# A change to a kernel

A Trainium2 kernel in Tile. Each change is traced through the code before it is run; then its result is given, and at the end why.

## The reference

~~~python
import math
import jax, jax.numpy as jnp
from jax import lax
import numpy as np
D_MODEL = 1024
BATCH = 1
SEQ = 1024
DEPTH = 2
N_A_LAYERS = DEPTH // 2
N_B_LAYERS = DEPTH - N_A_LAYERS
A_HEADS = 16
A_HEAD_DIM = D_MODEL // A_HEADS
A_QKV_WIDTH = 3 * A_HEADS * A_HEAD_DIM
Q_BLOCK = 128
B_GROUPS = ((128, 1), (512, 4), (2048, 16))
B_N_GROUPS = len(B_GROUPS)
B_HEADS_PER_GROUP = 8
B_HEAD_DIM = 64
B_WINDOW_STEPS = 128
B_Q_WIDTH = B_N_GROUPS * B_HEADS_PER_GROUP * B_HEAD_DIM
B_OUT_WIDTH = B_HEADS_PER_GROUP * B_HEAD_DIM
B_KV_WIDTH = 2 * B_Q_WIDTH
ALIBI_TOTAL_HEADS = B_N_GROUPS * B_HEADS_PER_GROUP
D_FF = 2816
CONV_WIDTH = 3
RMS_EPS = 1e-6
kernel_name = "yoco_fox_dilated_convffn_hybrid"
def rms_norm(x, g):
    xf = x.astype(jnp.float32)
    y = xf * lax.rsqrt(jnp.mean(xf * xf, axis=-1, keepdims=True) + RMS_EPS)
    return (y * g.astype(jnp.float32)).astype(x.dtype)
def conv_ffn(h, w_up, conv_w, conv_b, w_down):
    u = h @ w_up
    c = u.shape[-1]
    u = lax.conv_general_dilated(
        u, conv_w[:, None, :].astype(u.dtype), window_strides=(1,),
        padding=[(CONV_WIDTH - 1, 0)],
        dimension_numbers=("NWC", "WIO", "NWC"),
        feature_group_count=c) + conv_b
    a, gate = jnp.split(u, 2, axis=-1)
    return (jax.nn.silu(gate) * a) @ w_down
def forgetting_attention(q, k, v, log_f):
    S = q.shape[1]
    dh = q.shape[-1]
    scale = dh ** -0.5
    c = jnp.cumsum(log_f.astype(jnp.float32), axis=1).transpose(0, 2, 1)
    outs = []
    for i in range(S // Q_BLOCK):
        q0 = i * Q_BLOCK
        q1 = q0 + Q_BLOCK
        s = jnp.einsum("bqhd,bkhd->bhqk", q[:, q0:q1], k[:, :q1]).astype(jnp.float32) * scale
        s = s + c[:, :, q0:q1, None] - c[:, :, None, :q1]
        causal = jnp.arange(q0, q1)[:, None] >= jnp.arange(q1)[None, :]
        p = jax.nn.softmax(jnp.where(causal, s, -jnp.inf), axis=-1)
        outs.append(jnp.einsum("bhqk,bkhd->bqhd", p.astype(v.dtype), v[:, :q1]))
    return jnp.concatenate(outs, axis=1)
def dilated_branch(q, k, v, dil, slopes):
    B, S, H, Dh = q.shape
    W = B_WINDOW_STEPS
    period = dil * W
    Sp = -(-S // period) * period
    nb = Sp // period
    pad = ((0, 0), (0, Sp - S), (0, 0), (0, 0))
    def blocks(t):
        return jnp.pad(t, pad).reshape(B, nb, W, dil, H, Dh)
    def with_prev(t):
        prev = jnp.pad(t, ((0, 0), (1, 0), (0, 0), (0, 0), (0, 0), (0, 0)))[:, :nb]
        return jnp.concatenate([prev, t], axis=2)
    qb = blocks(q)
    kk = with_prev(blocks(k))
    vv = with_prev(blocks(v))
    s = jnp.einsum("bnirhd,bnjrhd->bnrhij", qb, kk).astype(jnp.float32) * (Dh ** -0.5)
    qi = jnp.arange(W)[:, None]
    kj = jnp.arange(2 * W)[None, :]
    dist = qi + W - kj
    band = (dist >= 0) & (dist <= W)
    first = (jnp.arange(nb)[:, None, None] == 0) & (kj < W)[None]
    valid = band[None] & ~first
    bias = -slopes[:, None, None] * (dil * dist).astype(jnp.float32)
    s = jnp.where(valid[None, :, None, None], s + bias, -jnp.inf)
    m = jnp.max(s, axis=-1, keepdims=True)
    p = jnp.exp(s - m)
    l = jnp.sum(p, axis=-1, keepdims=True)
    o = jnp.einsum("bnrhij,bnjrhd->bnirhd", (p / l).astype(v.dtype), vv)
    lse = (m + jnp.log(l))[..., 0]
    o = o.reshape(B, Sp, H, Dh)[:, :S]
    lse = lse.transpose(0, 1, 4, 2, 3).reshape(B, Sp, H)[:, :S]
    return o, lse
def setup_inputs(seed: int = 0) -> dict:
    key = jax.random.key(seed)
    ks = jax.random.split(key, 16)
    f32 = jnp.float32
    def nrm(k, shape, fan_in):
        return jax.random.normal(k, shape, f32) * (fan_in ** -0.5)
    def gain(k, shape):
        return 1.0 + 0.05 * jax.random.normal(k, shape, f32)
    return {
        "x": jax.random.normal(ks[0], (BATCH, SEQ, D_MODEL), f32),
        "a_w_in": nrm(ks[1], (N_A_LAYERS, D_MODEL, A_QKV_WIDTH + A_HEADS), D_MODEL),
        "a_b_f": 2.0 + 0.1 * jax.random.normal(ks[2], (N_A_LAYERS, A_HEADS), f32),
        "a_w_out": nrm(ks[3], (N_A_LAYERS, A_HEADS * A_HEAD_DIM, D_MODEL), A_HEADS * A_HEAD_DIM),
        "b_w_q": nrm(ks[4], (N_B_LAYERS, D_MODEL, B_Q_WIDTH), D_MODEL),
        "b_w_out": nrm(ks[5], (N_B_LAYERS, B_OUT_WIDTH, D_MODEL), B_OUT_WIDTH),
        "kv_norm_g": gain(ks[6], (D_MODEL,)),
        "w_kv": nrm(ks[7], (D_MODEL, B_KV_WIDTH), D_MODEL),
        "mix_norm_g": gain(ks[8], (DEPTH, D_MODEL)),
        "ffn_norm_g": gain(ks[9], (DEPTH, D_MODEL)),
        "ffn_w_up": nrm(ks[10], (DEPTH, D_MODEL, 2 * D_FF), D_MODEL),
        "ffn_conv_w": nrm(ks[11], (DEPTH, CONV_WIDTH, 2 * D_FF), CONV_WIDTH),
        "ffn_conv_b": 0.02 * jax.random.normal(ks[12], (DEPTH, 2 * D_FF), f32),
        "ffn_w_down": nrm(ks[13], (DEPTH, D_FF, D_MODEL), D_FF),
        "final_norm_g": gain(ks[14], (D_MODEL,)),
    }
def reference(x, a_w_in, a_b_f, a_w_out, b_w_q, b_w_out, kv_norm_g, w_kv,
              mix_norm_g, ffn_norm_g, ffn_w_up, ffn_conv_w, ffn_conv_b, ffn_w_down,
              final_norm_g):
    B, S, D = x.shape
    slopes = jnp.exp2(-8.0 * jnp.arange(1, ALIBI_TOTAL_HEADS + 1, dtype=jnp.float32)
                      / ALIBI_TOTAL_HEADS).reshape(B_N_GROUPS, B_HEADS_PER_GROUP)
    kv = None
    for layer in range(DEPTH):
        if layer < N_A_LAYERS:
            h = rms_norm(x, mix_norm_g[layer])
            proj = h @ a_w_in[layer]
            qkv = proj[..., :A_QKV_WIDTH].reshape(B, S, 3, A_HEADS, A_HEAD_DIM)
            log_f = jax.nn.log_sigmoid(
                proj[..., A_QKV_WIDTH:].astype(jnp.float32) + a_b_f[layer].astype(jnp.float32))
            o = forgetting_attention(qkv[:, :, 0], qkv[:, :, 1], qkv[:, :, 2], log_f)
            x = x + o.reshape(B, S, A_HEADS * A_HEAD_DIM) @ a_w_out[layer]
        else:
            if kv is None:
                kv = (rms_norm(x, kv_norm_g) @ w_kv).reshape(
                    B, S, 2, B_N_GROUPS, B_HEADS_PER_GROUP, B_HEAD_DIM)
            bl = layer - N_A_LAYERS
            h = rms_norm(x, mix_norm_g[layer])
            q = (h @ b_w_q[bl]).reshape(B, S, B_N_GROUPS, B_HEADS_PER_GROUP, B_HEAD_DIM)
            outs, lses = [], []
            for g, (window, dil) in enumerate(B_GROUPS):
                o_g, lse_g = dilated_branch(q[:, :, g], kv[:, :, 0, g], kv[:, :, 1, g],
                                            dil, slopes[g])
                outs.append(o_g)
                lses.append(lse_g)
            alpha = jax.nn.softmax(jnp.stack(lses, axis=0), axis=0)
            o = jnp.sum(alpha[..., None].astype(outs[0].dtype) * jnp.stack(outs, axis=0), axis=0)
            x = x + o.reshape(B, S, B_OUT_WIDTH) @ b_w_out[bl]
        h = rms_norm(x, ffn_norm_g[layer])
        x = x + conv_ffn(h, ffn_w_up[layer], ffn_conv_w[layer], ffn_conv_b[layer],
                         ffn_w_down[layer])
    return rms_norm(x, final_norm_g)
_drawn_inputs = setup_inputs
def setup_inputs(seed=0):
    import zlib
    import numpy as np
    out = dict(_drawn_inputs(seed))
    spreads = {}
    factors = {'kv_norm_g': 3.212, 'ffn_conv_b': 2.865}
    for name, (base, spread) in spreads.items():
        noise = np.random.default_rng([zlib.crc32(name.encode()), seed]).standard_normal(out[name].shape)
        drawn = base * np.exp(spread * noise) if base else spread * noise
        out[name] = __import__('jax').numpy.asarray(drawn.astype(out[name].dtype))
    for name, factor in factors.items():
        out[name] = (out[name] * factor).astype(out[name].dtype)
    return out
~~~

## The kernel

This version passes the check below. Parts that the changes do not touch are left out, as marked.

~~~python
from contextlib import ExitStack, nullcontext
import concourse.bass as bass
import concourse.tile as tile
from concourse import mybir
from concourse.masks import make_identity
from concourse._compat import with_exitstack
F32 = mybir.dt.float32
F32R = mybir.dt.float32r
I32 = mybir.dt.int32
AF = mybir.ActivationFunctionType
ALU = mybir.AluOpType
PSUM = bass.MemoryType.PSUM
DRAM = bass.MemoryType.DRAM
P = 128
S = 1024
D = 1024
KD = D // P
KH = KD // 2
NB = S // P
H2 = 512
D_FF = 2816
NF = D_FF // P
EPS = 1e-6
BIG = 1.0e30
INIT = 3.0e38
A_HEADS = 16
DILS = (1, 4, 16)
NG = len(DILS)
HPG = 8
CHUNKS = (2,) * 9 + (4,)
RATIO_A = 1.0
RATIO_B = 1.5
def slope(g, h):
    return float(2.0 ** (-8.0 * (g * HPG + h + 1) / (NG * HPG)))
def half(hf):
    return slice(hf * H2, (hf + 1) * H2)
def halves(t):
    return t[:, half(0)], t[:, half(1)]
@with_exitstack
def trunk(ctx, tc, x, a_w_in, a_b_f, a_w_out, b_w_q, b_w_out, kv_norm_g, w_kv,
          mix_norm_g, ffn_norm_g, ffn_w_up, ffn_conv_w, ffn_conv_b, ffn_w_down,
          final_norm_g, out):
    nc = tc.nc
    x = x[0]
    out = out[0]
    def pool(stack, name, bufs=1, **kw):
        return stack.enter_context(tc.tile_pool(name=name, bufs=bufs, reuse_waits="tile", **kw))
    const = pool(ctx, "const")
    dram = pool(ctx, "dram", space=DRAM)
    wp = pool(ctx, "wp")
    yp = pool(ctx, "yp")
    pmm = pool(ctx, "pmm", bufs=2, space=PSUM)
    ident = const.tile([P, P], F32, name="ident")
    make_identity(nc, ident)
# ... lines 55 to 62 left out
    def load_half(src, nk, cols, gain=None):
        raw, wh, wl = (wp.tile([P, H2], dt, name=n, bufs=b)[:, :nk * cols].rearrange(
            "p (k c) -> p k c", k=nk)
            for n, dt, b in (("wraw", F32, 3), ("wh", F32R, 6), ("wl", F32R, 6)))
        nc.sync.dma_start(raw, src)
        if gain is not None:
            nc.gpsimd.tensor_tensor(out=raw, in0=raw,
                                    in1=gain.unsqueeze(2).to_broadcast([P, nk, cols]),
                                    op=ALU.mult)
        nc.scalar.copy(wh, raw)
        nc.vector.tensor_tensor(out=wl, in0=raw, in1=wh.bitcast(F32), op=ALU.subtract)
# ... lines 74 to 84 left out
    def mm3(ps, terms):
        n = len(terms)
        for i, ((ah, al), (bh, bl)) in enumerate(terms):
# ... lines 88 to 90 left out
            yield 3 * ps.shape[1]
    def project(ps, w, hf):
        sl = half(hf)
        yield from mm3(ps, [(w[k], (yh[:, k, sl], yl[:, k, sl])) for k in range(len(w))])
    def stream(tasks):
        w = None
        for i, (load, body) in enumerate(tasks):
            w = w or load()
            ahead = tasks[i + 1][0]() if i + 1 < len(tasks) else None
            yield from body(w)
# ... lines 101 to 115 left out
    def split(h, l, src):
        nc.scalar.copy(h, src)
        return nc.vector.tensor_tensor(out=l, in0=src, in1=h.bitcast(F32), op=ALU.subtract).ins
    def rstd(r, ms, t):
# ... lines 120 to 124 left out
        nc.vector.scalar_tensor_tensor(out=r, in0=t, scalar=1.5, in1=r,
                                       op0=ALU.add, op1=ALU.mult)
    def mean_sq(ms, ss):
        nc.vector.tensor_scalar(out=ms, in0=ss, scalar1=1.0 / D, scalar2=EPS,
                                op0=ALU.mult, op1=ALU.add)
    def square_sums(fp, xT, hf, ds):
        acc, free = halves(fp.tile([P, S], F32, name="ca" if hf else "cg"))
        sq = [half_tile(fp) for _ in range(2)]
        for d in ds:
            nc.scalar.activation(sq[d % 2] if d else acc, xT[:, d, half(hf)], AF.Square)
            if d:
                nc.vector.tensor_tensor(out=acc, in0=acc, in1=sq[d % 2], op=ALU.add)
        return acc, free
    def token_rstd(fp, ps, xT, hf, sums=None):
# ... lines 139 to 146 left out
    def feature_rstd(fp, psum, xT, hf, sums=None):
        rt, r, first = token_rstd(fp, psum(), xT, hf, sums)
        ps = psum()
        for b in range(4):
            ins = nc.tensor.transpose(ps[:, b * P:(b + 1) * P],
                                      rt[:, b:b + 1].to_broadcast([P, P]), ident)
        nc.scalar.copy(r, ps)
        return r, (first, ins.ins)
# ... lines 155 to 167 left out
        return fp.tile([P, H2], F32, name="u", bufs=4)
    def mid_tile(fp, name):
        return fp.tile([P, S], F32R, name=name, bufs=3)
    def norm_half(fp, psum, xT, gain, hf, raw):
        sl = half(hf)
        xg = gained(raw[KH:], xT, gain, range(KH, KD), sl)
        r, _ = feature_rstd(fp, psum, xT, hf)
        for k in range(KH):
            normed(raw[k], xT, gain, k, sl, r)
        for k in range(KH):
            nc.gpsimd.tensor_tensor(out=raw[KH + k], in0=xg[k], in1=r, op=ALU.mult)
        for d in range(KD):
            split(yh[:, d, sl], yl[:, d, sl], raw[d])
    def transposed_pv(ap, ptr, po, v, cells, groups):
# ... lines 182 to 185 left out
        for i, c in enumerate(flat):
            if c is not None:
                nc.tensor.transpose(tp[:, i * P:(i + 1) * P], c, ident)
            if runs and runs[-1][0] == (c is None):
                runs[-1][2] = (i + 1) * P
            else:
                runs.append([c is None, i * P, (i + 1) * P])
# ... lines 193 to 197 left out
        for i, (kb, col, _) in enumerate(groups):
            for hl in range(2):
                first, last = cells
                nc.tensor.matmul(po[:, col:col + 2 * P], v(kb),
                                 pt[:, hl, i * 2 * P:(i + 1) * 2 * P],
                                 start=(first and i == 0 and hl == 0),
                                 stop=(last and i == len(groups) - 1 and hl == 1))
        yield 1000 * len(groups)
    def softmax(t, sc_cuts, masks, nm, l, rl):
        for ci, ((sc, a, b), m) in enumerate(zip(sc_cuts, masks)):
            nc.vector.tensor_tensor_reduce(
                out=t[:, a:b], in0=sc, in1=m, scale=1.0,
                scalar=INIT if ci == 0 else nm[ci - 1], op0=ALU.add, op1=ALU.min,
# ... lines 211 to 217 left out
    def add_parts(dst, po, tmp, view=lambda t: t):
        nc.scalar.copy(tmp, po[64:P])
        nc.vector.tensor_tensor(out=dst, in0=view(po[0:64]), in1=view(tmp), op=ALU.add)
    w_in = a_w_in[0]
    def forget_gate(gp, w):
# ... lines 223 to 226 left out
        for hf in range(2):
            ps = pmm.tile([P, H2], F32, name="mm")
            yield from project(ps[:A_HEADS], w, hf)
            nc.scalar.activation(z[:, half(hf)], ps[:A_HEADS], AF.Identity, bias=b_f)
# ... lines 231 to 233 left out
        nc.vector.scalar_tensor_tensor(out=e, in0=z, scalar=0.0, in1=e,
                                       op0=ALU.min, op1=ALU.subtract)
        nc.vector.tensor_tensor_scan(out=z, data0=one, data1=e, initial=0.0,
                                     op0=ALU.mult, op1=ALU.add)
# ... lines 238 to 248 left out
    def head_tiles_a(hp, u):
        heads = []
        for j in range(2):
# ... lines 252 to 254 left out
            heads.append(t)
        return heads
    def project_q_a(heads, w):
        for hf in range(2):
            sl = half(hf)
            ps = pmm.tile([P, H2], F32, name="mm")
            yield from project(ps, w, hf)
            for j, (s1, s2, m1, m2) in enumerate(heads):
                pj = ps[64 * j:64 * j + 64]
                nc.scalar.activation(s1[0:64, sl], pj, AF.Copy, scale=-0.125)
                nc.vector.scalar_tensor_tensor(out=s1[64:P, sl], in0=pj, scalar=-0.125,
                                               in1=s1[0:64, sl].bitcast(F32),
                                               op0=ALU.mult, op1=ALU.subtract)
                nc.vector.tensor_copy(s2[0:64, sl], s1[0:64, sl])
    def project_k_a(heads, w):
        for hf in range(2):
            sl = half(hf)
            ps = pmm.tile([P, H2], F32, name="mm")
            yield from project(ps, w, hf)
# ... lines 274 to 277 left out
    def project_v_a(vs, hf, w):
        for b in range(4):
            ps = pmm.tile([P, H2], F32, name="mm")
            sl = slice((4 * hf + b) * P, (4 * hf + b + 1) * P)
            yield from mm3(ps[:, :2 * P],
# ... lines 283 to 286 left out
    def scores_a(ap, psc, head, qg):
        s1, s2, m1, m2 = head
        probs = []
        for i in (2 * qg, 2 * qg + 1):
# ... lines 291 to 300 left out
            for c0, c1 in cuts:
# ... lines 302 to 306 left out
                scs.append((sc[:, :c1 - c0], c0, c1))
                yield 2 * w
# ... lines 309 to 311 left out
            probs.append(t)
        return probs
    def attend_a(ap, ps_, u, heads, v, last):
        psc, ptr, pov = ps_
        def values(qg, j, probs, o):
            po = pov.tile([P, H2], F32, name="po")
            for kp in range(qg + 1):
                groups = []
                for kb in (2 * kp, 2 * kp + 1):
                    ks = slice(kb * P, (kb + 1) * P)
                    groups.append((kb, 0, [None if kb > 2 * qg + q else probs[q][:, ks]
                                           for q in range(2)]))
                yield from transposed_pv(ap, ptr, po, lambda kb: v[kb // 4][:, kb % 4, j],
# ... lines 325 to 331 left out
        for qg in range(4):
            o = ap.tile([P, 2 * P], F32, name="o", bufs=2)
            for j in range(2):
                probs = yield from scores_a(ap, psc, heads[j], qg)
                if waiting:
                    yield from values(*waiting)
                waiting = (qg, j, probs, o)
        yield from values(*waiting)
    wq, wkv = b_w_q[0], w_kv
    QW = NG * HPG * 64
    def by_residue(g, hf):
        d = DILS[g]
        n = S // d
        if d == 1:
            return (lambda t: t), (lambda t: t[:, half(hf)])
# ... lines 347 to 349 left out
    def in_order(g, t, m):
        d = DILS[g]
        if d == 1:
            return t[:, half(m)]
# ... lines 354 to 357 left out
    def project_v_b(vT, v, g, ptr, w, banks):
        for hf in range(2):
            src, dst = by_residue(g, hf)
            ps = banks(hf)
            yield from project(ps, w, hf)
            nc.scalar.copy(dst(vT), src(ps))
            yield 0
        for b4 in range(2):
            tp = ptr.tile([P, H2], F32, name="tp")
            for b in range(4):
                nc.tensor.transpose(tp[:, b * P:(b + 1) * P],
                                    vT[:, (4 * b4 + b) * P:(4 * b4 + b + 1) * P], ident)
            dst = v[:, 4 * b4:4 * b4 + 4]
            split(dst[:, :, :, 0:64], dst[:, :, :, 64:P],
                  tp.rearrange("p (b j d) -> p b j d", b=4, j=2))
    def project_q_b(heads, g, w, banks):
        for hf in range(2):
            src, dst = by_residue(g, hf)
            ps = banks(hf)
            yield from project(ps, w, hf)
            for j, (s1, m1, m2) in enumerate(heads):
                pj = src(ps[64 * j:64 * j + 64])
                nc.scalar.activation(dst(s1[0:64]), pj, AF.Copy, scale=-0.125)
                nc.vector.scalar_tensor_tensor(out=dst(s1[64:P]), in0=pj, scalar=-0.125,
                                               in1=dst(s1[0:64]).bitcast(F32),
                                               op0=ALU.mult, op1=ALU.subtract)
            yield 0
    def project_k_b(heads, g, w, banks):
        for hf in range(2):
            src, dst = by_residue(g, hf)
            ps = banks(hf)
            yield from project(ps, w, hf)
            for j, (s1, m1, m2) in enumerate(heads):
                split(dst(m1[0:64]), dst(m2[0:64]), src(ps[64 * j:64 * j + 64]))
            yield 0
# ... lines 393 to 395 left out
    def scores_b(ap, psc, p, g, j, head, nm, ls, m):
# ... lines 397 to 403 left out
        for b in range(4 * m, 4 * m + 4):
# ... lines 405 to 420 left out
            yield 4 * P
        return cell
    def attend_b(ap, ps_, p, g, heads, v, og, nm, ls, each_half):
        psc, ptr, pov = ps_
        def values(m, j, cell):
# ... lines 426 to 434 left out
            for bi, bank in enumerate(banks):
                groups = [(kb, (q - f) * P, [cell.get((kb, q)), cell.get((kb, q + 1))])
                          for kb, q in bank]
                yield from transposed_pv(ap, ptr, po, lambda kb: v[:, kb, j],
# ... lines 439 to 444 left out
        for m in range(2):
            for j in range(2):
                cell = yield from scores_b(ap, psc, p, g, j, heads[j], nm, ls, m)
                if waiting:
                    yield from values(*waiting)
                waiting = (m, j, cell)
        yield from values(*waiting)
    def merge_b(ap, psc, ls, os, hf):
        sl = half(hf)
        lt = []
        for g in range(NG):
            tp = psc.tile([P, H2], F32, name="sc")
            tpr = tp.rearrange("p (t r) -> p r t", r=DILS[g])
            blocks = [4 * hf + i for i in range(4)] if g == 0 else (
                [2 * i + hf for i in range(4)] if g == 1 else list(range(NB)))
            for i, b in enumerate(blocks):
                if i % 4 == 0:
                    lx = ap.tile([P, 4, 2, 64], F32, name="lx", bufs=2)
                    step = 2 if g == 1 else 1
                    src = ls[:, g, :, b:b + 4 * step - step + 1:step]
                    nc.scalar.copy(lx, src.rearrange("p j b -> p b j").unsqueeze(3)
                                   .to_broadcast([P, 4, 2, 64]))
                lb = lx[:, i % 4].rearrange("p j d -> p (j d)")
                if g == 0:
                    nc.tensor.transpose(tp[:, i * P:(i + 1) * P], lb, ident)
                elif g == 1:
                    nc.tensor.transpose(tpr[:, i], lb, ident)
                else:
                    for r in range(2):
                        nc.tensor.matmul(tpr[:, 2 * b + r], lb,
                                         ident[:, 64 * r + 32 * hf:64 * r + 32 * hf + 32],
                                         start=True, stop=True)
            lt.append(tp)
        mx = ap.tile([P, 4, 2, 64], F32, name="lx", bufs=2).rearrange("p b j d -> p (b j d)")
        e = [ap.tile([P, H2], F32, name=f"e{g}") for g in range(NG)]
        nc.scalar.copy(mx, lt[0])
        for g in (1, 2):
            nc.vector.tensor_tensor(out=mx, in0=lt[g], in1=mx, op=ALU.max)
        for g in range(NG):
            nc.vector.tensor_tensor(out=e[g], in0=lt[g], in1=mx, op=ALU.subtract)
            nc.scalar.activation(e[g], e[g], AF.Exp)
        nc.gpsimd.tensor_tensor(out=mx, in0=e[0], in1=e[1], op=ALU.add)
        nc.gpsimd.tensor_tensor(out=mx, in0=mx, in1=e[2], op=ALU.add)
        for i in range(4):
            c = slice(i * P, (i + 1) * P)
            nc.vector.reciprocal(mx[:, c], mx[:, c])
        for g in range(NG):
            eng = nc.gpsimd if g == 0 else nc.vector
            eng.tensor_tensor(out=e[g], in0=os[g][:, sl], in1=e[g], op=ALU.mult)
        nc.vector.tensor_tensor(out=e[1], in0=e[1], in1=e[2], op=ALU.add)
        nc.vector.tensor_tensor(out=e[0], in0=e[0], in1=e[1], op=ALU.add)
        nc.vector.tensor_tensor(out=e[0], in0=e[0], in1=mx, op=ALU.mult)
        return e[0]
    placed = []
    def emit_o(ap, k, c, o, last):
        sl = slice(c * 2 * P, (c + 1) * 2 * P)
        if last:
            split(yh[:, k, sl], yl[:, k, sl], o)
            placed.append((k, c))
# ... lines 504 to 508 left out
    def reload(xT, n):
        for hf in range(2):
            sl = half(hf)
# ... lines 512 to 516 left out
    def blocks_done(gen):
        d = 0
        for n in gen:
            if n == 0:
                yield d
                d += 1
    def out_proj(w_out, hf, xT):
        def body(d, w):
            ps = pmm.tile([P, H2], F32, name="mm")
            yield from project(ps, w, hf)
            nc.vector.tensor_tensor(out=xT[:, d, half(hf)], in0=ps, in1=xT[:, d, half(hf)],
                                    op=ALU.add)
            yield 0
        return stream([(lambda d=d: load_cols(w_out, d * P), lambda w, d=d: body(d, w))
                       for d in range(KD)])
    def sides(y3):
        lo, hi, t0, t1 = slice(0, KH), slice(KH, KD), half(0), half(1)
        res = {n: (yh[:, k, t], yl[:, k, t])
               for n, k, t in (("B11", lo, t0), ("T1", lo, t1), ("B21", hi, t0), ("B22", hi, t1))}
        for n in ("T2", "T3", "T4"):
            res[n] = tuple(y3.tile([P, KH, H2], F32R, name=n + p) for p in "hl")
        return res
    def first_half(fp, psum, xT, gain, B, raw):
        norm_half(fp, psum, xT, gain, 0, raw)
        for k in range(KH):
            nc.gpsimd.tensor_tensor(out=raw[KH + k], in0=raw[KH + k], in1=raw[k],
                                    op=ALU.subtract)
            for n, src in (("T2", raw[k]), ("T4", raw[KH + k])):
                nc.sync.dma_start(B[n][1][:, k].bitcast(F32), src)
    def second_half(fp, psum, xT, gain, B, raw, sums):
        sl = half(1)
        b11, diff = (B[n][1].bitcast(F32) for n in ("T2", "T4"))
        b12, b22 = raw[:KH], gained(raw[KH:], xT, gain, range(KH, KD), sl)
        r, steps = feature_rstd(fp, psum, xT, 1, sums)
        def part(n, k, src):
            return split(B[n][0][:, k], B[n][1][:, k], src)
        for k in range(KH):
            normed(b12[k], xT, gain, k, sl, r)
        for k in range(KH):
            t1 = half_tile(fp)
            nc.vector.tensor_tensor(out=t1, in0=b12[k], in1=b11[:, k], op=ALU.subtract)
            part("T1", k, t1)
        t3 = b12
        for k in range(KH):
            with tc.issue_after(done) if k else nullcontext():
                nc.gpsimd.tensor_tensor(out=b22[k], in0=b22[k], in1=r, op=ALU.mult)
            done = nc.gpsimd.tensor_tensor(out=t3[k], in0=b22[k], in1=b12[k],
                                           op=ALU.subtract).ins
        for k in range(KH):
            t2 = half_tile(fp)
            nc.vector.tensor_tensor(out=t2, in0=t3[k], in1=b11[:, k], op=ALU.add)
            last = part("T2", k, t2)
        with tc.issue_after(last):
            for k in range(KH):
                part("T3", k, t3[k])
        with tc.issue_after(done):
            for k in range(KH):
                t4 = half_tile(fp)
                nc.gpsimd.tensor_tensor(out=t4, in0=diff[:, k], in1=t3[k], op=ALU.subtract)
                with tc.issue_after(last):
                    part("T4", k, t4)
        with tc.issue_after(last):
            for k in range(KH):
                part("B22", k, b22[k])
        return steps
    LOAD, PREP, SPLIT = 6, 5, 3
    def ffn(l, xT, fp, psu, y3, B, norm):
        cw = conv[l]
        wu = ffn_w_up[l].rearrange("(k p) c -> p k c", p=P)
        wd = ffn_w_down[l].rearrange("(f p) d -> p f d", p=P)
        mids = {}
        def blocks(t):
            return t.rearrange("p (k c) -> p k c", c=P)
        def tap(c, fb, hf):
            u = half_tile(fp)
            a = hf * H2
            nc.scalar.activation(u, c[:, half(hf)], AF.Identity, bias=cw[:, 3, fb:fb + 1],
                                 scale=cw[:, 2, fb:fb + 1])
            for i in (1, 2):
                t = max(a, i)
                nc.vector.scalar_tensor_tensor(out=u[:, t - a:], in0=c[:, t - i:a + H2 - i],
                                               scalar=cw[:, 2 - i, fb:fb + 1], in1=u[:, t - a:],
                                               op0=ALU.mult, op1=ALU.add)
            return u
        def hl():
# ... lines 602 to 607 stand in the diff
                    block, half_ = n[1], int(n[2]) - 1
                    if f != 1:
                        raw[n] = (wp.tile([P, H2], F32, name="wraw", bufs=3) if block == "1" else
                                  fp.tile([P, H2], F32, name="fraw", bufs=2))
                    else:
                        if block not in pairs:
                            pairs[block] = mid_tile(fp, "mh" if block == "1" else "ml")
                        raw[n] = halves(pairs[block].bitcast(F32))[half_]
                    fb = f if block == "1" else NF + f
                    nc.sync.dma_start(blocks(raw[n]), wu[:, half_ * KH:half_ * KH + KH,
                                                         fb * P:(fb + 1) * P])
            def prep(n):
                w[n] = hl()
                def combine(dst, a, b, op):
                    nc.gpsimd.tensor_tensor(out=raw[dst], in0=raw[a], in1=raw[b], op=op)
                if n == "S1":
                    raw[n] = fp.tile([P, H2], F32, name="sraw", bufs=2)
# ... lines 625 to 632 stand in the diff
                elif n == "S3":
                    raw[n] = raw["A21"]
                    combine(n, "A11", "A21", ALU.subtract)
            def part(n):
                split(*w[n], raw[n])
            def product(n, bn, bank, start):
                if start:
                    ps[bank] = psu.tile([P, H2], F32, name="up")
                (ah, al), (bh, bl) = w[n], B[bn]
                for k in range(KH):
                    c = slice(k * P, (k + 1) * P)
                    for i, (a, b) in enumerate(((ah, bh), (ah, bl), (al, bh))):
                        nc.tensor.matmul(ps[bank], a[:, c], b[:, k],
                                         start=(start and k == 0 and i == 0),
                                         stop=(k == KH - 1 and i == 2),
                                         skip_group_check=True)
            def tile_of(n):
# ... lines 650 to 660 stand in the diff
            def middle(hf):
                if f not in mids:
                    if f < NF - 1:
                        mids[f] = [mid_tile(fp, n) for n in ("mh", "ml")]
                    else:
                        m = y3.tile([P, KH, H2], F32R, name="T2h").rearrange("p k t -> p (k t)")
                        mids[f] = [m[:, :S], m[:, S:]]
# ... lines 668 to 694 stand in the diff
        def down_step(f0, nf, c0, hfs):
            cols = H2 // nf
            w = []
            def prep():
                w.extend(hl())
                w.append(wp.tile([P, H2], F32, name="wraw", bufs=3))
                nc.sync.dma_start(w[2].rearrange("p (f d) -> p f d", f=nf),
                                  wd[:, f0:f0 + nf, c0:c0 + cols])
            def use():
                for d in range(c0 // P, (c0 + cols) // P):
                    for hf in hfs:
                        sl = half(hf)
                        ps = (pmm.tile([P, H2], F32, name="mm") if len(hfs) > 1 else
                              psu.tile([P, H2], F32, name="up"))
                        terms = []
                        for i in range(nf):
                            c = slice(i * cols + d * P - c0, i * cols + d * P - c0 + P)
                            mh, ml = mids[f0 + i]
                            terms.append(((w[0][:, c], w[1][:, c]), (mh[:, sl], ml[:, sl])))
                        run(mm3(ps, terms))
                        nc.vector.tensor_tensor(out=xT[:, d, sl], in0=ps, in1=xT[:, d, sl],
                                                op=ALU.add)
            return lambda: None, prep, lambda: split(*w), use
        first = [up_steps(f) for f in range(2)]
        steps = [first[f][i] for i0, i1 in ((0, 2), (2, 3), (3, 7)) for f in range(2)
                 for i in range(i0, i1)]
        done = 2
        f0 = 0
        for nf in CHUNKS:
            ahead = f0 + nf + 1 if f0 + nf + CHUNKS[-1] < NF else NF if f0 + nf == NF else f0 + nf + 1
            while done < min(ahead, NF):
                steps += up_steps(done)
                done += 1
            if f0 + nf < NF:
                steps += [down_step(f0, nf, c, (0, 1)) for c in range(0, D, H2 // nf)]
            else:
                for hf in range(2):
                    steps += [down_step(f0, nf, c, (hf,)) for c in range(0, D, H2 // nf)]
            f0 += nf
        n = len(steps)
        for i in range(-LOAD, n):
            if i == 0:
                first, second = norm()
            if 0 <= i + SPLIT < n:
                steps[i + SPLIT][2]()
            if 0 <= i + PREP < n:
                steps[i + PREP][1]()
            if i + LOAD < n:
                steps[i + LOAD][0]()
            if 1 <= i <= 3:
                with tc.issue_after(first if i == 1 else second):
                    steps[i][3]()
            elif i >= 0:
                steps[i][3]()
            if i in (n - 1 - D * CHUNKS[-1] // H2, n - 1):
                yield int(i == n - 1)
    def finish(fp, psum, y3, xT, hf):
        rt, _, _ = token_rstd(fp, psum(), xT, hf)
        if hf == 0:
            finish.gain = g = y3.tile([P, KH, H2], F32R, name="T4h").bitcast(F32) \
                .rearrange("p k t -> p (k t)")[:, :D]
            nc.sync.dma_start(g, final_norm_g.rearrange("(o d) -> o d", o=1).to_broadcast([P, D]))
        for b in range(4):
            tb = 4 * hf + b
            xn = y3.tile([P, KH, H2], F32R, name=("T3h", "T3l")[b % 2]).bitcast(F32) \
                .rearrange("p k t -> p (k t)")[:, :D]
            for h2 in range(2):
                tp = psum()
                for k in range(4):
                    nc.tensor.transpose(tp[:, k * P:(k + 1) * P],
                                        xT[:, 4 * h2 + k, tb * P:(tb + 1) * P], ident)
                nc.vector.scalar_tensor_tensor(out=xn[:, half(h2)], in0=tp, scalar=rt[:, b:b + 1],
                                               in1=finish.gain[:, half(h2)],
                                               op0=ALU.mult, op1=ALU.mult)
            nc.sync.dma_start(out[tb * P:(tb + 1) * P, :], xn)
    conv = [None, None]
    right = ExitStack()
    with ExitStack() as st:
        psc = pool(st, "psc", bufs=3, space=PSUM)
        ptr = pool(st, "ptr", bufs=2, space=PSUM)
        pov = pool(st, "pov", space=PSUM)
        ps_ = (psc, ptr, pov)
        hp_r = pool(right, "heads_ar", side="right")
        vp = pool(st, "va")
        NP = A_HEADS // 2
        heads, vals = {}, {}
        def tasks_a(u):
            def q(w):
                heads[u] = head_tiles_a(hp_l if u % 2 else hp_r, u)
                yield from project_q_a(heads[u], w)
            def v(uu, hf, w):
                vals[uu, hf] = [vp.tile([P, 4, 2, P], F32R, name="v", bufs=6) for _ in range(2)]
                yield from project_v_a(vals[uu, hf], hf, w)
            def lv(uu):
                return load_cols(w_in, 2 * D + uu * 2 * P, cols=2 * P)
            def end(w):
                yield None
            ts = [(lambda: load_cols(w_in, u * P), q),
# ... lines 793 to 795 left out
            elif u < NP - 1:
                uu, hf = (u + 1) // 2, (u + 1) % 2
                ts.append((lambda: lv(uu), lambda w: v(uu, hf, w)))
            return ts + [(lambda: True, end)]
        with ExitStack() as s0:
            p0 = pool(s0, "first")
            xins = []
            g0 = p0.tile([P, D], F32, name="g0")
            for tb in range(NB):
                xin = p0.tile([P, D], F32, name="xin", bufs=NB)
                xins.append(xin)
                nc.sync.dma_start(xin, x[tb * P:(tb + 1) * P, :])
                if tb == 0:
# ... lines 809 to 817 left out
                for hd in range(2):
                    tp = psc.tile([P, H2], F32, name="sc")
                    for k in range(4):
                        kk = 4 * hd + k
                        nc.tensor.transpose(tp[:, k * P:(k + 1) * P],
                                            y[:, kk * P:(kk + 1) * P], ident)
                    sl = (slice(None), slice(4 * hd, 4 * hd + 4), slice(tb * P, (tb + 1) * P))
                    split(yh[sl], yl[sl], tp.rearrange("p (k t) -> p k t", k=4))
            gp = pool(s0, "gate")
# ... lines 827 to 833 left out
            for tb, xin in enumerate(xins):
                for hd in range(2):
                    tp = ptr.tile([P, H2], F32, name="tp")
                    for k in range(4):
                        kk = 4 * hd + k
                        nc.tensor.transpose(tp[:, k * P:(k + 1) * P],
                                            xin[:, kk * P:(kk + 1) * P], ident)
                    xo = p0.tile([P, 4, P], F32, name="xo", bufs=2)
                    nc.scalar.copy(xo, tp.rearrange("p (k t) -> p k t", k=4))
                    nc.sync.dma_start(x_sp[4 * hd:4 * hd + 4, :, tb * P:(tb + 1) * P]
# ... lines 844 to 850 left out
            nc.tensor.transpose(tp[:, :40], rows, ident[:40, :40])
            nc.vector.tensor_copy(gains, tp[:, :40])
            g_mix = [gains[:, 0:8], gains[:, 8:16]]
            g_ffn = [gains[:, 16:24], gains[:, 24:32]]
            g_kv = gains[:, 32:40]
            for l in range(2):
# ... lines 857 to 864 left out
                for w in range(4):
                    nc.tensor.transpose(tp[:, w * 2 * NF:(w + 1) * 2 * NF], crow[:, w],
                                        ident[:2 * NF, :2 * NF])
                nc.vector.tensor_copy(taps, tp[:, :8 * NF].rearrange("p (w f) -> p w f", w=4))
            nc.sync.dma_start(conv_sp, taps)
        hp_l = pool(st, "heads_al")
        ap = pool(st, "attn_a")
        causal = ap.tile([P, H2], F32, name="causal")
        nc.gpsimd.memset(causal, 0.0)
        nc.gpsimd.affine_select(out=causal, in_=causal, compare_op=ALU.is_ge, fill=BIG,
                                base=H2 - P, pattern=[[-1, H2]], channel_multiplier=1)
        for u in range(NP):
            if u == NP - 1:
                right.close()
                xT = pool(right, "xA", side="right").tile([P, KD, S], F32, name="xT")
                reload(xT, u)
                filler = out_proj(a_w_out[0], 0, xT)
            v = [vals[u // 2, hf][u % 2] for hf in range(2)]
            weave(attend_a(ap, ps_, u, heads[u], v, u == NP - 1), filler, RATIO_A,
                  lambda: u < NP - 1 or (u, 1) in placed)
    def after_mixer(st, l, w_out, xT):
        fp = pool(st, f"ffn{l}")
        y3 = pool(st, f"y3{l}")
        B = sides(y3)
        psu = pool(st, f"psu{l}", bufs=6, space=PSUM)
        def mm():
            return pmm.tile([P, H2], F32, name="mm")
        raw = [h for _ in range(2) for n in ("mh", "ml")
               for h in halves(mid_tile(fp, n).bitcast(F32))]
        first_half(fp, lambda: psu.tile([P, H2], F32, name="up"), xT, g_ffn[l], B, raw)
        sums = square_sums(fp, xT, 1, blocks_done(out_proj(w_out, 1, xT)))
        for hf in ffn(l, xT, fp, psu, y3, B,
                      lambda: second_half(fp, mm, xT, g_ffn[l], B, raw, sums)):
            yield hf, fp, mm, y3
    with ExitStack() as st:
        for hf, fp, mm, y3 in after_mixer(st, 0, a_w_out[0], xT):
            for d in range(KD):
                nc.sync.dma_start(x_sp[d][:, half(hf)], xT[:, d, half(hf)])
            raws = [y3.tile([P, KH, H2], F32R, name=("T3", "T4")[hf] + p).bitcast(F32)
                    for p in "hl"]
            raw = [t[:, k] for t in raws for k in range(KH)]
            norm_half(fp, mm, xT, None, hf, raw)
    taps = const.tile([P, 4, 2 * NF], F32, name="conv")
    nc.sync.dma_start(taps, conv[1])
    conv[1] = taps
    with ExitStack() as st:
        psc = pool(st, "pscb", bufs=3, space=PSUM)
        ptr = pool(st, "ptrb", bufs=2, space=PSUM)
        pov = pool(st, "povb", space=PSUM)
        ps_ = (psc, ptr, pov)
        right.close()
        hp_r = pool(right, "heads_br", side="right")
        vtp = pool(right, "vtb", side="right")
        ap = pool(st, "attn_b")
        hp_l = pool(st, "heads_bl")
        dist_i = ap.tile([P, 2 * P], F32, name="bias", bufs=2).bitcast(I32)
        nc.gpsimd.iota(dist_i, pattern=[[-1, 2 * P]], base=P, channel_multiplier=1)
# ... lines 922 to 932 left out
        def tasks_b(i):
            p, g = units[i]
            base = (g * HPG + 2 * p) * 64
            def banks(n):
                def bank(hf):
                    if i == 0 and n + hf in (1, 2):
                        return psc.tile([P, H2], F32, name="sc")
                    return pmm.tile([P, H2], F32, name="mm")
                return bank
            def v(w):
                vT = vtp.tile([P, S], F32, name="vT")
                vals[i] = ap.tile([P, NB, 2, P], F32R, name="v", bufs=2)
                yield from project_v_b(vT, vals[i], g, ptr, w, banks(0))
            def q(w):
# ... lines 947 to 949 left out
                yield from project_q_b(heads[i], g, w, banks(1))
            def k(w):
                yield from project_k_b(heads[i], g, w, banks(2))
            def by_halves(ws):
                parts = [f(w) for f, w in zip((v, q, k), ws)]
                for part in parts:
                    for c in part:
                        yield c
                        if c == 0:
                            break
                for part in parts:
                    yield from part
            def end(w):
                yield None
# ... lines 964 to 972 left out
        for i, (p, g) in enumerate(units):
# ... lines 974 to 977 left out
            def lse(sl):
                nc.scalar.activation(ls[sl], ls[sl], AF.Ln)
                nc.vector.tensor_tensor(out=ls[sl], in0=ls[sl], in1=nm[sl], op=ALU.subtract)
# ... lines 981 to 984 left out
            def each_half(m):
# ... lines 986 to 990 left out
                elif g == 0 and m == 1:
# ... lines 992 to 1002 left out
    with ExitStack() as st:
        for hf, fp, mm, y3 in after_mixer(st, 1, b_w_out[0], xT):
            finish(fp, mm, y3, xT, hf)
# ... lines 1006 to 1010 left out
def kernel(**inputs):
# ... lines 1012 to 1017 left out
    for name in _INS:
        a = _np.ascontiguousarray(inputs[name])
        arrays[f"in_{name}_dram"] = a
        args.append(nc.dram_tensor(f"in_{name}_dram", a.shape, mybir.dt.from_np(a.dtype),
                                   kind="ExternalInput").ap())
    for i, (shape, dtype) in enumerate(_OUTS):
        dt = mybir.dt.from_np(_np.dtype(dtype))
        args.append(nc.dram_tensor(f"out_{i}_dram", shape, dt, kind="ExternalOutput").ap())
# ... lines 1026 to 1029 left out
~~~

## The check

Each version is built for the chip and then run in the instruction-level simulator with its race detector on. The run must end, and the outputs must be finite and agree with the reference within bounds. A version can fail by a data race, a semaphore race, a deadlock, NaN or inf, wrong values, a read of memory that it has not written, or a refusal by the build. The simulator fills memory that was never written with NaN and refuses most reads of bytes that still belong to an earlier tile. Tile gives a tile its slot at its first write; tiles of one tag take their slots in the order in which the code first writes them, while other ready work may be reordered; a deadlock over slots is found when the kernel is built. The race detector takes semaphore waits and drains, with what follows from them, as order. Queue order serves between TensorE's matmuls and transposes, except in the row-tile case below; on another engine it does not order a compute instruction's write after an earlier compute instruction's read, whatever the distance. It also counts as data races, when nothing orders them, two engines on one PSUM bank and 32-partition quadrant, reads included; two matmuls from different row tiles of one tiling mode into one bank and quadrant; and two Pool instructions in which different Q7 cores both read or both write the same 16 partitions, the cores being counted from each operand's start partition. A wait on an engine's compute instruction covers its earlier compute instructions. Most reads of SBUF or PSUM bytes last written under another tensor's name are refused, padding included.

## Change 1, to the kernel above

~~~diff
--- before.py
+++ after.py
@@ -602,6 +602,7 @@
             return [wp.tile([P, H2], F32R, name=n, bufs=6) for n in ("wh", "wl")]
         def up(f):
             raw, w, t, ps = {}, {}, {}, {}
+            begun = set()
             pairs = {}
             def load(*names):
                 for n in names:
@@ -625,8 +626,11 @@
                     combine(n, "A21", "A22", ALU.add)
                 elif n == "S4":
                     raw[n] = raw["A12"]
-                    combine(n, "A12", "A11", ALU.add)
-                    combine(n, n, "S1", ALU.subtract)
+                    if "S2" in raw:
+                        combine(n, "A12", "S2", ALU.subtract)
+                    else:
+                        combine(n, "A12", "A11", ALU.add)
+                        combine(n, n, "S1", ALU.subtract)
                 elif n == "S2":
                     raw[n] = raw["S1"]
                     combine(n, "S1", "A11", ALU.subtract)
@@ -650,11 +654,13 @@
                 if n not in t:
                     t[n] = fp.tile([P, S], F32, name=n)
                 return halves(t[n])
-            def snap(n, hf, bank):
-                nc.scalar.copy(tile_of(n)[hf], ps[bank])
-            def add(n, hf, bank, n1, hf1):
-                nc.vector.tensor_tensor(out=tile_of(n)[hf], in0=ps[bank], in1=tile_of(n1)[hf1],
-                                        op=ALU.add)
+            def put(n, hf, bank):
+                dst = tile_of(n)[hf]
+                if (n, hf) in begun:
+                    nc.vector.tensor_tensor(out=dst, in0=ps[bank], in1=dst, op=ALU.add)
+                else:
+                    nc.scalar.copy(dst, ps[bank])
+                begun.add((n, hf))
             def gate(hf):
                 t["gate", hf] = u = tap(t["cg"], NF + f, hf)
                 nc.scalar.activation(u, u, AF.Silu)
@@ -668,27 +674,35 @@
                 u = tap(t["ca"], f, hf)
                 nc.vector.tensor_tensor(out=u, in0=u, in1=t["gate", hf], op=ALU.mult)
                 split(*(m[:, half(hf)] for m in mids[f]), u)
-            def c11():
-                snap("cg", 0, "X")
-                add("ca", 0, "Q", "cg", 0)
+            def first_sums():
+                put("cg", 0, "X")
+                nc.vector.tensor_tensor(out=tile_of("ca")[0], in0=ps["Q"], in1=tile_of("cg")[0],
+                                        op=ALU.add)
+                begun.remove(("cg", 0))
+                put("cg", 1, "Z")
             none = lambda: None
-            return [
+            order = [
                 (lambda: load("A11"), "A11",
                  lambda: product("A11", "B11", "X", True)),
                 (lambda: load("A12"), "A12",
-                 lambda: (product("A12", "B21", "Q", True), f != 1 and c11())),
+                 lambda: product("A12", "B21", "Q", True)),
                 (lambda: load("A21", "A22"), "S1",
-                 lambda: (product("S1", "T1", "Z", True), f != 1 and snap("cg", 1, "Z"))),
+                 lambda: (product("S1", "T1", "Z", True), f != 1 and first_sums())),
                 (none, "S4",
-                 lambda: (f == 1 and (c11(), snap("cg", 1, "Z")), product("S4", "B22", "Z", False), snap("ca", 1, "Z"))),
+                 lambda: (f == 1 and first_sums(),
+                          product("S4", "B22", "Z", False), put("ca", 1, "Z"),
+                          f > 1 and middle(1))),
                 (none, "S2",
-                 lambda: (product("S2", "T2", "X", False), add("ca", 1, "X", "ca", 1))),
+                 lambda: (product("S2", "T2", "X", False), put("ca", 1, "X"))),
                 (none, "S3",
-                 lambda: (product("S3", "T3", "X", False), add("cg", 1, "X", "cg", 1))),
+                 lambda: (product("S3", "T3", "X", False), put("cg", 1, "X"))),
                 (none, "A22",
-                 lambda: (product("A22", "T4", "X", False), snap("cg", 0, "X"),
-                          gate(0), middle(0), gate(1), middle(1))),
-            ], prep, part
+                 lambda: (product("A22", "T4", "X", False), put("cg", 0, "X"),
+                          gate(0), middle(0), gate(1), f < 2 and middle(1))),
+            ]
+            if f > 1:
+                order.append(order.pop(3))
+            return order, prep, part
         def up_steps(f):
             steps, prep, part = up(f)
             return [(ld, lambda n=n: prep(n), lambda n=n: part(n), use) for ld, n, use in steps]
~~~

### Trace

1. The diff, hunk by hunk.
 - `begun = set()` in `up`: Python state per f, no buffer.
 - `prep("S4")`: two forms, writing in place into `raw["A12"]` (tag `wraw`, 3 slots) and reading `raw["S2"]` (tag `sraw`, 2 slots) in the new one.
 - `snap` and `add` become `put`: the first call copies from PSUM, later ones add PSUM onto tile `ca` or `cg`.
 - `c11` becomes `first_sums`: writes `cg` half 0, `ca` half 0 and `cg` half 1 from banks X, Q and Z.
 - The list becomes `order`; for f > 1 `order.append(order.pop(3))` moves S4 to the end, and `middle(1)` moves with it.

2. Algebra of the banks, f > 1. The uses run A11, A12, S1, S2, S3, A22, S4.
 - X = A11·B11 and Q = A12·B21, then Z = S1·T1.
 - `first_sums` makes cg0 = X, ca0 = Q + cg0, removes ("cg", 0) from `begun`, and makes cg1 = Z.
 - S2 adds to X; `put("ca", 1, "X")` finds no entry and copies. S3 adds to X; `put("cg", 1, "X")` adds onto cg1.
 - A22 adds to X; `put("cg", 0, "X")` copies, because the entry was removed.
 - S4 adds to Z, which then holds S1·T1 + S4·B22; `put("ca", 1, "Z")` adds that onto ca1.
 The four outputs are the same sums as before, provided the weights are the named ones.

3. f = 0 and f = 1. The list keeps S4 at index 3, so its prep precedes that of S2, `"S2" in raw` is false, and the old two combines run. For f = 0, `first_sums` moves from the A12 use to the S1 use; X gets no further product until S2, so the values hold. For f = 1, `first_sums` still opens the S4 use. The diff adds `f < 2 and middle(1)` at A22. These two trips keep their results.

4. PSUM. Does the longer life of Z break accumulation? `start` is true only for product S1 on Z, and each of X, Q and Z is its own `psu` tile `[P, H2]` of F32, which is 2048 bytes, one bank. The Trainium skill (PSUM) says the first matmul clears the written bits of its bank and quadrants only, so X's later products do not touch Z's bits. The ScalarE copy of Z in between neither sets nor clears bits. S4·B22 therefore adds onto S1·T1. The `up` tag has 6 slots against 3 per f, so two f fit.

5. Operands of `put`: `in0=ps[bank]` is the only PSUM input, `in1=dst` is SBUF fp32 and equals the output in place, elementwise at the same addresses. This is a form of the removed `add`, legal for VectorE.

6. Slots of `wraw`. Does A12 living until S4's split starve the tag? Let up f occupy steps s to s+6. In one trip i the code runs split of i+3, prep of i+5, load of i+6, then the use. A11's last reader is prep S3 (step s+4, trip s-1). A12's last reader is split S4 (step s+6, trip s+3).
 - Another up follows: A11' loads at trip s+1 and A12' at s+2, so A12, A11' and A12' fill 3 slots.
 - Down steps follow: down s+7 takes a slot at trip s+2. At trip s+3 the split of S4 frees A12 before the prep of s+8.
 Every request is met by an accessor earlier in the code, so no cycle forms here.

7. Slots of `fraw`: A22's split is now at step s+5, trip s+2; the next A21' and A22' load at trip s+3 at the earliest. `sraw`: S2's tile is read by prep S4 at trip s+1, and the next S1' prep for a following up is at trip s+4. Both fit in 2 slots. Tile `u` has 4: gate(0), middle(0), gate(1), middle(1) are four tiles in order.

8. In-place weights. Which raw tiles are overwritten by a later prep, and is the earlier name already split? `part` is `split(*w[n], raw[n])`, and it reads whatever the tile holds at that point in the code. Prep of step t runs at trip t-5; split of step t runs at trip t-3, and within a trip split comes before prep. So an in-place successor must stand at least two steps behind the name it overwrites.
 - A12 to S4: index 1 to 6, five steps; A12 is split at trip s-2, S4 is prepared at s+1. Safe.
 - A21 to S3: A21 is never split under its own name. S1's prep, which reads it through the A21 + A22 combine, is at s-3; S3's prep is at s-1. Safe.
 - S1 to S2: `raw[n] = raw["S1"]` then `combine(n, "S1", "A11", ALU.subtract)`.

9. S1 to S2 run by hand, f = 2. The interleaved f = 0 and 1 take steps 0 to 13, so s = 14; S1 is step 16 and S2 is step 17.
 - Trip 11: `prep("S1")` writes A21 + A22 into the sraw tile.
 - Trip 12: `prep("S2")` writes S1 - A11 into the same tile.
 - Trip 13: step 16 is split: `part("S1")` copies the tile into `wh` and `wl`. It now holds S2.
 - Trip 14: step 17 is split from the same bytes, giving S2 again.
 In the old order S2 was step 18: its prep was also at trip 13, after the split in that trip. Moving S4 from between them removed that one-step margin.

10. Does Tile's dependency tracking repair this? It follows the order in which the code issues the accesses. The split of S1 is traced after the write of S2, so it becomes a read after that write and is ordered behind it. No access is unordered, no byte is unwritten, and the tile is alive. The result is simply the wrong operand.

11. Middle and last trips. Every f from 2 to 21 uses one contiguous list from `up_steps(f)`, so S1 and S2 are adjacent in each. For f = 21, `mids` takes tag `T2h` at `middle(0)`, in the A22 use, after product S2 has read B's T2; the order there holds. The S1 fault is present for 20 of 22 feature blocks in both layers.

12. Size of the fault. Z becomes (S1 - A11)·T1 rather than S1·T1, so second-half `ca` and `cg` each lose A11·(B12 - B11), a term of the size of an ordinary projection. It passes through the convolution and SiLU into `middle`, finite, and into all of the second half's tokens. Tap overlap leaves the first half untouched in the first FFN. The error is far from rounding.

13. Weighing. Banks, slots and operands close on printed lines. The only fault found is that S2's prep overwrites S1's raw tile one trip before S1 is split, certain on every schedule because it is set by code order. The forecast is a run that builds, finishes without a race, and gives finite outputs that miss the reference.

Verdict before the run: it gives wrong values (chance of passing: 3 in 100).

### Result

The version gave wrong values.

~~~text
output 0 (1, 1024, 1024): relative error 7.529e-01 (under 2e-2 is asked for); farthest at (0, 847, 886): -2.672980546951294 for 2.9870543479919434
~~~

## Trying a fix

Steps 8 and 9 found it: for f > 1, `prep("S2")` overwrites S1's `sraw` bytes one trip before `part("S1")`. The 7.529e-01 at token 847, in the second half, fits Z formed from S2. S2 needs its own tile there; moving S2 would break X's partial sums.

~~~diff
--- before.py
+++ after.py
@@ -633,5 +633,6 @@
                         combine(n, n, "S1", ALU.subtract)
                 elif n == "S2":
-                    raw[n] = raw["S1"]
+                    raw[n] = (raw["S1"] if f < 2 else
+                              fp.tile([P, H2], F32, name="sraw", bufs=2))
                     combine(n, "S1", "A11", ALU.subtract)
                 elif n == "S3":
~~~

S1 now survives until its split, and S4 still reads S2 as A12 - S2. The risk is the two `sraw` slots: f = 0 and 1 hold two S1 tiles at once, so they stay in place. For f > 1, S1 and S2 fill both; their last readers are at trips s-1 and s+1, before the next S1 prep at s+4 or later. No space is added, and the sums of step 2 then hold. Chance of passing: 93 in 100.

The patched version passed the check.

The pass confirms that S1's bytes must last until its split has read them; the new `sraw` tile cures the fault and keeps S4 last for f > 1. It was not run on a chip. "The 7.529e-01 at token 847" joins two things: 7.529e-01 is output 0's relative error. "moving S2 would break X's partial sums" holds for S2 moved behind S3; S4 put back between S1 and S2 keeps X right, but takes back the change. S2's in-place reuse is given up for f > 1.

## Why change 1 failed

The deciding rule is a distance: the loop with `SPLIT` 3 and `PREP` 5 lets a weight be overwritten in place only by a step at least two places later. S4 supplied that distance before the change.

The wrong operand is fixed by code order, and Tile orders the read after the overwrite, so a chip would compute the same wrong sums (not run).

The trace in hindsight. Step 9 decided it, using the two-step rule of step 8. Step 10 rightly found an ordered read of the wrong operand instead of a race. The result bears out step 12's large, finite error; the farthest element is in the second half, but one element cannot show that the first half is clean. The failing run reached the output comparison, which agrees with steps 6 and 7 that no slot deadlock stops it. The patched version passed with the banks, `put` and the S4 form of steps 1 to 5 left as they were, so the check found no second fault behind the first.

To carry over. When steps of a software pipeline are reordered, recheck each buffer that one step's early stage overwrites in place: the previous name's last read must still be issued earlier, because Tile orders accesses as the code issues them.
